# A change to a kernel

A Trainium2 kernel in Tile. Each change is traced through the code before it is run; then its result is given, and at the end why.

## The inputs

From the reference program:

~~~python
D_MODEL = 1024
BATCH = 1
SEQ = 1024
DEPTH = 4
GRID_W = 64
CTX_LEN = 256
N_MIXERS = 3
HEAD_DIM = 64
MIX_WIDTH = D_MODEL
A_HEADS = 16
A_KV_HEADS = 4
A_GROUP = A_HEADS // A_KV_HEADS
A_IN = A_HEADS * HEAD_DIM + 2 * A_KV_HEADS * HEAD_DIM + MIX_WIDTH
B_HEADS = MIX_WIDTH // HEAD_DIM
WIN_H = 8
WIN_W = 16
B_IN = 3 * B_HEADS * HEAD_DIM + MIX_WIDTH
C_HEADS = MIX_WIDTH // (2 * HEAD_DIM)
C_V_DIM = 2 * HEAD_DIM
C_IN = 2 * C_HEADS * 2 * HEAD_DIM + C_HEADS * C_V_DIM + MIX_WIDTH
N_A = (DEPTH + 2) // 3
N_B = (DEPTH + 1) // 3
N_C = DEPTH // 3
Q_BLOCK = 128
QB_ROWS = Q_BLOCK // GRID_W
ROPE_BASE = 10000.0
EPS = 1e-6
NEG_INF = -1e30
kernel_name = "hybrid_dit_interleaved_gqa_na_diff"
_drawn_inputs = setup_inputs
def setup_inputs(seed: int = 0) -> dict:
    key = jax.random.key(seed)
    ks = jax.random.split(key, 28)
    f32 = jnp.float32
    def nrm(k, shape, scale):
        return jax.random.normal(k, shape, f32) * scale
    def gain(k, shape):
        return 1.0 + 0.02 * jax.random.normal(k, shape, f32)
    d_in = D_MODEL ** -0.5
    d_mix = MIX_WIDTH ** -0.5
    return {
        "x": nrm(ks[0], (BATCH, SEQ, D_MODEL), 1.0),
        "c": nrm(ks[1], (BATCH, D_MODEL), 1.0),
        "ctx": nrm(ks[2], (BATCH, CTX_LEN, D_MODEL), 1.0),
        "c_ctx": nrm(ks[3], (D_MODEL,), 1.0),
        "norm_g": gain(ks[4], (DEPTH, D_MODEL)),
        "ada_w": nrm(ks[5], (DEPTH, D_MODEL, 3 * D_MODEL), 0.5 * d_in),
        "ada_b": nrm(ks[6], (DEPTH, 3 * D_MODEL), 0.01),
        "a_w_in": nrm(ks[7], (N_A, D_MODEL, A_IN), d_in),
        "a_q_g": gain(ks[8], (N_A, HEAD_DIM)),
        "a_k_g": gain(ks[9], (N_A, HEAD_DIM)),
        "a_w_out": nrm(ks[10], (N_A, MIX_WIDTH, D_MODEL), d_mix),
        "b_w_in": nrm(ks[11], (N_B, D_MODEL, B_IN), d_in),
        "b_q_g": gain(ks[12], (N_B, HEAD_DIM)),
        "b_k_g": gain(ks[13], (N_B, HEAD_DIM)),
        "b_rpb": nrm(ks[14], (N_B, B_HEADS, 2 * WIN_H - 1, 2 * WIN_W - 1), 0.1),
        "b_w_out": nrm(ks[15], (N_B, MIX_WIDTH, D_MODEL), d_mix),
        "c_w_in": nrm(ks[16], (N_C, D_MODEL, C_IN), d_in),
        "c_q_g": gain(ks[17], (N_C, HEAD_DIM)),
        "c_k_g": gain(ks[18], (N_C, HEAD_DIM)),
        "c_lam_q1": nrm(ks[19], (N_C, HEAD_DIM), 0.1),
        "c_lam_k1": nrm(ks[20], (N_C, HEAD_DIM), 0.1),
        "c_lam_q2": nrm(ks[21], (N_C, HEAD_DIM), 0.1),
        "c_lam_k2": nrm(ks[22], (N_C, HEAD_DIM), 0.1),
        "c_subln_g": gain(ks[23], (N_C, C_V_DIM)),
        "c_w_out": nrm(ks[24], (N_C, MIX_WIDTH, D_MODEL), d_mix),
    }
def setup_inputs(seed=0):
    import zlib
    import numpy as np
    out = dict(_drawn_inputs(seed))
    spreads = {}
    factors = {'norm_g': 8.0,
     'ada_b': 7.758,
     'a_q_g': 8.0,
     'a_k_g': 8.0,
     'b_q_g': 8.0,
     'b_k_g': 8.0,
     'b_rpb': 8.0,
     'c_q_g': 8.0,
     'c_k_g': 8.0,
     'c_lam_q1': 8.0,
     'c_lam_k1': 8.0,
     'c_lam_q2': 8.0,
     'c_lam_k2': 8.0,
     'c_subln_g': 8.0}
    for name, (base, spread) in spreads.items():
        noise = np.random.default_rng([zlib.crc32(name.encode()), seed]).standard_normal(out[name].shape)
        drawn = base * np.exp(spread * noise) if base else spread * noise
        out[name] = __import__('jax').numpy.asarray(drawn.astype(out[name].dtype))
    for name, factor in factors.items():
        out[name] = (out[name] * factor).astype(out[name].dtype)
    return out
~~~

## The kernel

This version passes the check below. Parts that the changes do not touch are left out, as marked.

~~~python
import math
from contextlib import ExitStack
import numpy as np
import concourse.bass as bass
import concourse.tile as tile
from concourse import mybir
from concourse.masks import make_identity
from concourse._compat import with_exitstack
F32 = mybir.dt.float32
F32R = mybir.dt.float32r
BF16 = mybir.dt.bfloat16
AF = mybir.ActivationFunctionType
ALU = mybir.AluOpType
AX = mybir.AxisListType
PSUM = bass.MemoryType.PSUM
DRAM = bass.MemoryType.DRAM
P = 128
D = 1024
KT = D // P
SEQ = 1024
CTX = 256
TOK = SEQ + CTX
HD = 64
GRID_W = 64
ROWS = SEQ // GRID_W
WIN_H, WIN_W = 8, 16
DEPTH = 4
EPS = 1e-6
ROPE_BASE = 10000.0
GROUPS = ((0, 4), (4, 4), (8, 2))
RPAD = 136
RLEN = 768
COLS = ((0, 24), (8, 32), (24, 32), (40, 24))
TSPAN = 480
def shape_constants():
# ... lines 36 to 43 left out
    rope = np.stack([np.tile(cos, (1, 4)), np.tile(sin, (1, 4))]).astype(np.float32)
    row, col = t // GRID_W, t % GRID_W
    cs = np.clip(col - WIN_W // 2, 0, GRID_W - WIN_W)
    rs = np.clip(row - WIN_H // 2, 0, ROWS - WIN_H)
    nc_, nr_ = GRID_W - WIN_W + 1, ROWS - WIN_H + 1
    sel = np.zeros((nc_ + nr_, SEQ), np.float32)
    pen = np.full((nc_ + nr_ + 1, TOK), -1e30, np.float32)
    for i in range(nc_):
        sel[i] = cs == i
# ... lines 53 to 59 left out
    sel = np.stack([sel, sel[:, order]])
    pen = np.stack([pen, np.concatenate([pen[:, order], pen[:, SEQ:]], 1)])
# ... lines 62 to 68 left out
def hl(scr):
    return [(scr, 0, False), (scr, 1, False)]
NSEL = (GRID_W - WIN_W + 1) + (ROWS - WIN_H + 1)
class Net:
    def __init__(self, ctx, tc, ins, out, depth):
        self.tc, self.nc, self.ins, self.out, self.depth = tc, tc.nc, ins, out, depth
        nc = self.nc
        self.sb = ctx.enter_context(tc.tile_pool(name="sb", bufs=1))
        self.ps = ctx.enter_context(tc.tile_pool(name="ps", bufs=1, space=PSUM))
        self.dr = ctx.enter_context(tc.tile_pool(name="dr", bufs=1, space=DRAM))
        self.n = 0
        self.consts()
    WHOLES, HALVES = 42, 12
    def uid(self, s):
        self.n += 1
        return f"{s}_{self.n}"
    def slot(self, shape, dt=F32, name="g"):
        w = int(np.prod(shape[1:]))
        assert w <= 1024
        if w <= 512:
            t = self.sb.tile([P, 512], dt, tag="h", name=self.uid(name), bufs=self.HALVES)
        else:
            t = self.sb.tile([P, 1024], dt, tag="g", name=self.uid(name), bufs=self.WHOLES)
        t = t[: shape[0], :w]
        if len(shape) == 3:
            t = t.rearrange("p (a b) -> p a b", b=shape[2])
        elif len(shape) == 4:
            t = t.rearrange("p (a b c) -> p a b c", b=shape[2], c=shape[3])
        return t
    def small(self, shape, tag, bufs, dt=F32):
        return self.sb.tile(shape, dt, tag=tag, name=self.uid(tag), bufs=bufs)
    def pa(self, name="pa"):
        return self.ps.tile([P, 1024], F32, tag="pa", name=self.uid(name), bufs=3)
    def pb(self, name="pb"):
        return self.ps.tile([P, 512], F32, tag="pb", name=self.uid(name), bufs=2)
    def dram(self, shape, dt=F32, name="d"):
        n = self.uid(name)
        return self.dr.tile(shape, dt, tag=n, name=n, bufs=1)
    def dma(self, out, in_):
        if out.dtype == F32R:
            out = out.bitcast(F32)
        if in_.dtype == F32R:
            in_ = in_.bitcast(F32)
        self.nc.sync.dma_start(out, in_)
    def round_act(self, out, in_, scale=1.0):
        self.nc.scalar.activation(out, in_, AF.Copy, scale=scale)
    def round_pool(self, out, in_):
        self.nc.gpsimd.tensor_scalar(out=out, in0=in_, scalar1=1.0, scalar2=0.0, op0=ALU.mult, op1=ALU.add)
    def sub(self, out, a, b):
        self.nc.vector.tensor_tensor(out, a, b, op=ALU.subtract)
    def rsqrt(self, ss, n, scale, extra=None):
        nc = self.nc
        r = self.small([P, 16], "rstd", 6)[:, :n]
        if extra is None:
            nc.gpsimd.tensor_scalar(out=r, in0=ss, scalar1=scale, scalar2=EPS, op0=ALU.mult, op1=ALU.add)
        else:
            nc.gpsimd.tensor_tensor(extra, extra, extra, op=ALU.mult)
            nc.gpsimd.tensor_scalar(out=extra, in0=extra, scalar1=EPS, scalar2=0.0, op0=ALU.mult, op1=ALU.add)
            nc.gpsimd.tensor_scalar(out=r, in0=ss, scalar1=scale, scalar2=0.0, op0=ALU.mult, op1=ALU.add)
            nc.gpsimd.tensor_tensor(r, r, extra, op=ALU.add)
        nc.gpsimd.tensor_tensor(r, r, self.mhalf[:, :n], op=ALU.pow)
        return r
    def consts(self):
        nc, sb, ins = self.nc, self.sb, self.ins
        c = lambda shape, name, dt=F32: sb.tile(shape, dt, tag=name, name=name, bufs=1)
# ... lines 134 to 159 left out
    def ada_steps(self, l, parts=(0, 1, 2)):
        nc, ins = self.nc, self.ins
# ... lines 162 to 165 left out
        st = {}
        def load(part, k):
            w = self.slot([P, D], name="adaw")
            self.dma(w, ins["ada_w"][l, k * P : (k + 1) * P, part * D : (part + 1) * D])
            st[part, k] = w
        def mult(part, ks):
            if ks[0] == 0:
                st["acc"] = self.pa("ada")
            for h in range(2):
                for k in ks:
# ... lines 176 to 183 left out
                    )
        def rows(part):
            st["rows"] = self.slot([P, D], name="adar")
            nc.scalar.activation(st["rows"], st["acc"], AF.Copy)
            self.dma(st["rows"][2:3], ins["ada_b"][l : l + 1, part * D : (part + 1) * D])
# ... lines 189 to 222 left out
            def step(i=i):
                if i < len(todo):
                    for k in range(4):
                        load(todo[i][0], todo[i][1] * 4 + k)
                if i:
                    p, h = todo[i - 1]
                    mult(p, [h * 4 + k for k in range(4)])
# ... lines 230 to 235 left out
    def new_h(self):
        self.h = {}
    def norm_rows(self, xn, x):
        nc = self.nc
        junk = self.small([P, D], "junk", 1, BF16)
        ss = self.small([P, 16], "ss", 4)[:, :1]
        nc.scalar.activation(junk, x, AF.Square, accum_out=ss)
        nc.vector.tensor_scalar_mul(xn, x, self.rsqrt(ss, 1, 1.0 / D))
    def transposed(self, xn):
        pt = self.pa("xT")
        for k in range(KT):
            self.nc.tensor.transpose(pt[:, k * P : (k + 1) * P], xn[:, k * P : (k + 1) * P], self.ident)
        return pt.rearrange("p (k c) -> p k c", c=P)
# ... lines 249 to 278 left out
    def h_op(self, which, t, k):
        o = (t % 2) * P
        return self.h[t // 2, k // 4][which][:, k % 4, o : o + P]
    def weight_steps(self, w, c0, width):
        n = 1024 // width
        parts = []
        def step(a):
            raw = self.slot([P, n, width], name="wraw")
            self.dma(raw, w[a * n * P : (a + 1) * n * P, c0 : c0 + width].rearrange("(k p) c -> p k c", p=P))
            hi = self.slot([P, n, width], F32R, "whi")
            lo = self.slot([P, n, width], F32R, "wlo")
            self.round_pool(hi, raw)
            self.sub(lo, raw, hi)
            parts.append((hi, lo))
        return (lambda which, k: parts[k // n][which][:, k % n, :]), [lambda a=a: step(a) for a in range(KT // n)]
    def weights(self, w, c0, width):
        f, steps = self.weight_steps(w, c0, width)
        for x in steps:
            x()
        return f
    PROD = ((0, 0), (0, 1), (1, 0))
# ... lines 300 to 302 left out
        ps = self.pa("proj").rearrange("p (t c) -> p t c", c=256)[:, :n, :]
# ... lines 304 to 318 left out
        ps = self.proj_tokens(wop, g).rearrange("p t (h d) -> p (t h) d", d=HD)
# ... lines 320 to 325 left out
        nc.vector.tensor_tensor(y, ps, rstd.unsqueeze(2).to_broadcast([P, m, HD]), op=ALU.mult)
# ... lines 327 to 355 left out
        hi = self.slot([P, 2, n * P], F32R, "qkhi")
        lo = self.slot([P, 2, n * P], F32R, "qklo")
# ... lines 358 to 379 left out
    def proj_v(self, wop, g, scr):
        t0, n = g
        ps = self.proj_tokens(wop, g)
        v = self.slot([P, n, 256], name="v")
        self.nc.scalar.activation(v, ps, AF.Copy)
        self.dma(scr[t0 * P : (t0 + n) * P, :].rearrange("(t p) c -> p t c", p=P), v)
    def proj_z_tokens(self, wop, g, scr, gain):
        t0, n = g
        ps = self.proj_tokens(wop, g)
        z = self.slot([P, n, 256], name="z")
        self.nc.scalar.activation(z, ps, AF.Silu)
        z3 = z.rearrange("p t (h d) -> p (t h) d", d=P)
        self.nc.gpsimd.tensor_tensor(z3, z3, gain.unsqueeze(1).to_broadcast([P, n * 2, P]), op=ALU.mult)
        self.dma(scr[t0 * P : (t0 + n) * P, :].rearrange("(t p) c -> p t c", p=P), z)
# ... lines 394 to 396 left out
        ps = self.pa("zT")
# ... lines 398 to 411 left out
    def run_blocks(self, w, blocks, lag=2):
        late = []
        nxt = self.first_w
        for i, (c0, steps) in enumerate(blocks):
            wop = nxt
            if i + 1 < len(blocks):
                nxt = self.weights(w, blocks[i + 1][0], 256)
            for f, args in steps:
                late.append(f(wop, *args()) if callable(args) else f(wop, *args))
                if len(late) > lag:
                    g = late.pop(0)
                    if g is not None:
                        g()
        for g in late:
            if g is not None:
                g()
    class Heads:
        def __init__(self, net, name, parts=2, w=TOK, swap=False):
            self.t = net.dram([4, parts, HD, w], F32R, name)
            self.parts, self.w, self.swap = parts, w, swap
        def ap(self, off, ap):
            return bass.AP(tensor=self.t.tensor, offset=self.t.offset + off, ap=ap)
        def at(self, i, part):
            if self.parts == 1:
                part = 0
            elif self.swap:
                part = 1 - part
            return (i * self.parts + part) * HD * self.w
        def write(self, part, b, t0, n):
            w = self.w
            return self.ap(self.at(2 * b, part) + t0, [[self.parts * HD * w, 2], [w, HD], [1, n]])
        def one(self, i, part, t0, n, heads=1):
            w = self.w
            ap = [[w, HD], [1, n]]
            if heads > 1:
                ap.insert(1, [self.parts * HD * w, heads])
            return self.ap(self.at(i, part) + t0, ap)
        def both(self, i, t0, n, heads=1):
            w = self.w
            ap = [[w, 2 * HD], [1, n]]
            if heads > 1:
                ap.insert(1, [2 * HD * w, heads])
            return self.ap(i * 2 * HD * w + t0, ap)
        def twice(self, i, part, t0, n):
            return self.ap(self.at(i, part) + t0, [[0, 2], [self.w, HD], [1, n]])
    def load_k(self, scr, i, n):
        nc = self.nc
        kc = self.slot([P, 2, n, CTX], F32R, "kc")
        self.dma(kc[:, 0], scr.both(i, SEQ, CTX, heads=n))
        self.dma(kc[0:HD, 1], scr.one(i, 0, SEQ, CTX, heads=n))
        nc.gpsimd.memset(kc[HD : HD + 1, 1].bitcast(F32), 1.0)
        out = []
        for h in range(n):
            k1 = self.slot([P, SEQ], F32R, "k1")
            k2 = self.slot([HD + 1, SEQ], F32R, "k2")
            self.dma(k1, scr.both(i + h, 0, SEQ))
            self.dma(k2[0:HD], scr.one(i + h, 0, 0, SEQ))
            nc.gpsimd.memset(k2[HD : HD + 1].bitcast(F32), 1.0)
            out.append(((k1, k2), kc[:, :, h, :]))
        return out
    @staticmethod
    def k_op(K, which, kt):
        lat, kc = K
        if kt < 8:
            return lat[which][:, kt * P : (kt + 1) * P]
        return kc[:, which, (kt - 8) * P : (kt - 7) * P]
    def load_q(self, scr, heads, t0, n):
        q1 = self.slot([P, 2, n], F32R, "q1")
        q2 = self.slot([HD + 1, 2, n], F32R, "q2")
        for hh, i in enumerate(heads):
            self.dma(q1[:, hh, :], scr.twice(i, 0, t0, n))
        self.dma(q2[0:HD], scr.one(heads[0], 1, t0, n, heads=2))
        return q1, q2
    def max_rows(self, M, n, dst, wide=False):
        nc = self.nc
        mm = self.small([P, 32], "mm", 2)[:, :n]
        nc.vector.tensor_reduce(out=mm, in_=M, axis=AX.X, op=ALU.max)
        pt = self.pa("mT") if wide else self.pb("mT")
        nc.tensor.transpose(pt[:n, :P], mm, self.ident)
        mr = self.small([32, P], "mr", 2, F32R)
        nc.scalar.activation(mr[:n], pt[:n, :P], AF.Copy, scale=-1.0)
        for d, lo, hi in dst:
            self.dma(d, mr[lo:hi])
    def split_out(self, og, scr, pair, t0, n):
        hi = self.slot([P, n], F32R, "oghi")
        lo = self.slot([P, n], F32R, "oglo")
        self.round_pool(hi, og)
        self.sub(lo, og, hi)
        for d, src in zip(scr, (hi, lo)):
            self.dma(d[:, pair, :n], src)
    def inverse(self, s, n):
        nc = self.nc
        r = self.slot([P, n], name="r0")
        nc.scalar.activation(r, s, AF.Ln)
        nc.scalar.activation(r, r, AF.Exp, scale=-1.0)
        nc.gpsimd.tensor_tensor(s, s, r, op=ALU.mult)
        nc.vector.scalar_tensor_tensor(out=r, in0=s, scalar=-2.0, in1=r, op0=ALU.add, op1=ALU.mult)
        return r
    class Unit:
        pass
    def softmax_unit(self, qscr, heads, Ks, vsrc, zscr, ogscr, pair, t0, n, kts, finish):
# ... lines 513 to 516 left out
        st = {}
        def load():
            st["q"] = self.load_q(qscr, heads, t0, n)
            st["K"] = Ks()
            st["M"] = self.small([P, 8, 2], "M", 2)
            st["v"] = vsrc()
        def max_lat(hh, qt):
            q1 = st["q"][0]
            ps = self.pa("sl")
            k1 = st["K"][hh][0][0]
            for c in range(2):
                nc.tensor.matmul(
                    ps[:, c * 512 : c * 512 + 512],
                    q1[:, hh, qt * P : (qt + 1) * P],
                    k1[:, c * 512 : c * 512 + 512],
                    start=True,
                    stop=True,
                )
            nc.vector.tensor_reduce(out=st["M"][:, hh * nq + qt, 0:1], in_=ps, axis=AX.X, op=ALU.max)
        def max_ctx(hh):
            q1 = st["q"][0]
            ps = self.pa("sc").rearrange("p (q k) -> p q k", k=CTX)
            kc = st["K"][hh][1]
            for qt in range(nq):
                nc.tensor.matmul(ps[:, qt, :], q1[:, hh, qt * P : (qt + 1) * P], kc[:, 0, :], start=True, stop=True)
            o = st["M"][:, hh * nq : (hh + 1) * nq, 1 if lat else 0]
            nc.vector.tensor_reduce(out=o, in_=ps[:, :nq, :], axis=AX.X, op=ALU.max)
        def rows():
            q2 = st["q"][1]
            d = q2[HD : HD + 1].rearrange("o h q -> o (h q)")
            self.max_rows(st["M"][:, : 2 * nq, : 2 if lat else 1], 2 * nq, [(d, 0, 2 * nq)])
        def scores(j, kt):
# ... lines 549 to 553 left out
            for hh in range(2):
                K = st["K"][hh]
# ... lines 556 to 562 left out
        u.load, u.rows = load, rows
        u.maxima = [lambda h=h, q=q: max_lat(h, q) for h in range(2) for q in range(nq)] if lat else []
        u.maxima += [lambda h=h: max_ctx(h) for h in range(2)]
        u.body, u.end = finish(st, scores, kts, n, nq, pair, t0, zscr, ogscr)
        return u
    def finish_chunk(self, o, accs, n, t0, zscr, ogscr, pair, wide=False):
        nc = self.nc
        sp = (self.pa("sum") if wide else self.pb("sum"))[:, :n]
        for a, acc in enumerate(accs):
            for hh in range(2):
                nc.tensor.matmul(
                    sp[hh * HD : (hh + 1) * HD, :],
                    self.ones[:, :HD],
                    acc[:, hh, :],
                    start=a == 0,
                    stop=a == len(accs) - 1,
                    tile_position=(0, hh * HD),
                )
        s = self.slot([P, n], name="s")
        nc.scalar.activation(s, sp, AF.Copy)
        z = self.slot([P, n], name="zl")
        self.dma(z, zscr[:, pair % 2, t0 : t0 + n])
        og = self.slot([P, n], name="og")
        nc.vector.tensor_tensor(og, o, z, op=ALU.mult)
        r = self.inverse(s, n)
        nc.vector.scalar_tensor_tensor(out=og, in0=og, scalar=-1.0, in1=r, op0=ALU.mult, op1=ALU.mult)
        self.split_out(og, ogscr, pair, t0, n)
    def finish_plain(self, st, scores, kts, n, nq, pair, t0, zscr, ogscr):
        nc = self.nc
        N = len(kts)
# ... lines 593 to 612 left out
        def body(j, kt):
            scores(j, kt)
            if j > 0:
                pv(j - 1, kts[j - 1])
            if j == N - 1:
                pv(j, kt)
        def end():
            accs = [st["acc", s] for s in range(2) if ("acc", s) in st]
            self.finish_chunk(st["o"], accs, n, t0, zscr, ogscr, pair)
        return [lambda j=j, kt=kt: body(j, kt) for j, kt in enumerate(kts)], end
    LEAD = 5
    def run_units(self, units, extra=()):
        pre = self.nc.scalar.preload_act_table_set("natural_log_exp_and_others")
        self.tc.keep_in_program_order(pre)
        ev = []
        t, prev = 0.0, 8.0
        for u in units:
            n = len(u.body)
            first = t - self.LEAD - prev
            ev.append((first - 6, u.load))
            if hasattr(u, "load2"):
                ev.append((t - self.LEAD - 2, u.load2))
            for i, m in enumerate(u.maxima):
                ev.append((first + prev * (i + 0.5) / len(u.maxima), m))
            ev.append((t - self.LEAD, u.rows))
            for i, b in enumerate(u.body):
                ev.append((t + i, b))
            ev.append((t + n + 0.5, u.end))
            t, prev = t + n, n
        for lo, hi, steps in extra:
            for i, x in enumerate(steps):
                ev.append((t * (lo + (hi - lo) * (i + 0.5) / len(steps)), x))
        for _, f in sorted(ev, key=lambda e: e[0]):
            f()
    def out_proj(self, l, wop, og, tiles):
# ... lines 648 to 650 left out
        self.new_h()
        new = {t: self.out[t * P : (t + 1) * P, :] if last else self.dram([P, D], name="xres") for t in tiles}
        def load(h, t):
            s = 0 if t < 8 else 1
            cs = slice(h * 512, h * 512 + 512)
            c, o = (t // 4, (t % 4) * P) if t < 8 else (2, (t - 8) * P)
            ot = []
            for w_ in range(2):
                a = self.slot([P, 8, P], F32R, "ogt")
                self.dma(a, og[c][w_][:, :, o : o + P])
                ot.append(a)
            if s not in gts:
                gts[s] = self.slot([P, D], name="gt")
                self.dma(gts[s], self.gate[l][s])
            if h == 0 or last:
                full = x = self.slot([P, 512], name="xo")
            else:
                full = self.slot([P, D], name="xo")
                self.dma(full[:, :512], new[t][:, :512])
                x = full[:, cs]
            self.dma(x, self.xres[t][:, cs])
            return ot, full, x
# ... lines 673 to 703 left out
    def first_block(self, l):
        kind, j = l % 3, l // 3
        return (self.ins[("a_w_in", "b_w_in", "c_w_in")[kind]][j], 1024, 256)
# ... lines 707 to 709 left out
        self.dma(gb, bass.AP(tensor=g.tensor, offset=g.offset, ap=[[0, P], [1, HD]]))
# ... lines 711 to 728 left out
    def layer_a(self, l, j, need_ctx, extra):
        ins = self.ins
# ... lines 731 to 739 left out
        def q_args(b, g):
            if not qtab:
                qtab.append(self.rope_tables(qg))
            return (g, hl(qscr[b])) + qtab[0]
        blocks = [(1024, [(self.proj_qk, (g, hl(kscr)) + ktab) for g in GROUPS])]
        blocks.append((1280, [(self.proj_v, (g, vscr)) for g in GROUPS]))
# ... lines 746 to 754 left out
        def vload():
            if not vt:
                for t0, n in GROUPS:
                    s = self.slot([P, n, 256], name="vl")
                    self.dma(s, vscr[t0 * P : (t0 + n) * P, :].rearrange("(t p) c -> p t c", p=P))
                    vt.append(s)
        cache = {}
        units = []
        def kget(g):
            if g not in cache:
                cache[g] = self.load_k(kscr, g, 1)
            return cache[g] * 2
        for g in range(4):
            def vsrc(g=g):
                vload()
                return lambda hh, kt: vt[kt // 4][:, kt % 4, g * HD : (g + 1) * HD]
            todo = [(c * 512, 512, list(range(10)), pr, og[c]) for c in range(2) for pr in range(2)]
            if need_ctx:
                todo += [(SEQ, CTX, [8, 9], pr, og[2]) for pr in range(2)]
            for t0, n, kts, pr, o in todo:
                units.append(
# ... lines 776 to 782 left out
    def bias_tables(self, rpb):
        nc = self.nc
        nh = rpb.shape[0]
        fwd = self.slot([nh, RLEN], name="rpbf")
        nc.vector.memset(fwd, 0.0)
        self.dma(
            fwd[:, RPAD : RPAD + 480].rearrange("h (r c) -> h r c", c=32)[:, :, 0:31], rpb
        )
        nc.vector.tensor_scalar_mul(fwd, fwd, HD**0.5)
        rev = self.slot([nh, RLEN], name="rpbr")
        nc.vector.tensor_copy(rev, fwd[:, ::-1])
        out = []
        for a in (fwd, rev):
            d = self.dram([nh, RLEN], name="rpb")
            self.dma(d, a)
            out.append(d)
        return out
    def load_bias(self, dst, tabs, h, i):
        d = tabs[1 - i]
        o = (RLEN - RPAD - 32 * 3 - 7 - TSPAN, RPAD + 32 * 10 + 23 + 1 - TSPAN)[i]
        self.dma(
            dst, bass.AP(tensor=d.tensor, offset=d.offset + h * RLEN + o, ap=[[32, 8], [1, 16], [1, TSPAN]])
        )
    MROW = HD + NSEL
    def unit_b(self, q, k, i0, tabs, h0, vsrc, zscr, ogs, pair, need_ctx):
        nc = self.nc
        u = self.Unit()
        st = {}
        R = self.MROW
        SC = HD**-0.5
        grid = lambda a: a.rearrange("p (r c) -> p r c", c=GRID_W)
        NM = 20 if need_ctx else 16
        def load():
            for hh in range(2):
                q2t = self.slot([R, SEQ], F32R, "q2t")
                self.dma(q2t[0:HD], q["t"].one(i0 + hh, 0, 0, SEQ))
                self.dma(q2t[HD:R], self.sel[1])
                k2n = self.slot([R, SEQ], F32R, "k2n")
                self.dma(k2n[0:HD], k["n"].one(i0 + hh, 0, 0, SEQ))
                self.dma(k2n[HD:R], self.pen[0, :NSEL, :SEQ])
                st["max", hh] = (q2t, k2n)
            c = self.slot([P, 4, CTX], F32R, "kc")
            self.dma(c[:, 0:2, :], k["t"].both(i0, SEQ, CTX, heads=2))
            self.dma(c[0:HD, 2:4, :], k["t"].one(i0, 0, SEQ, CTX, heads=2))
            for hh in range(2):
                self.dma(c[HD : R + 1, 2 + hh, :], self.pen[0, :, SEQ:])
            st["c"] = c
            st["T"] = []
            for i in range(2):
                T = self.slot([P, 2, TSPAN], name="bias")
                for hh in range(2):
                    self.load_bias(T[:, hh, :], tabs, h0 + hh, i)
                st["T"].append(T.rearrange("p h (r c) -> p h r c", c=32)[:, :, ::-1, ::-1])
            if need_ctx:
                qc = self.slot([P, 4, CTX], F32R, "qc")
                self.dma(qc[:, 0:2, :], q["n"].both(i0, SEQ, CTX, heads=2))
                self.dma(qc[0:HD, 2:4, :], q["n"].one(i0, 0, SEQ, CTX, heads=2))
                for hh in range(2):
                    self.dma(qc[HD:R, 2 + hh, :], self.sel[0, :, :CTX])
                st["qc"] = qc
            st["M"] = self.small([P, 20, 2], "Mb", 2)
        def load2():
            for hh in range(2):
                q1 = self.slot([P, SEQ], F32R, "q1")
                self.dma(q1, q["n"].both(i0 + hh, 0, SEQ))
                q2 = self.slot([R + 1, SEQ], F32R, "q2")
                self.dma(q2[0:HD], q["n"].one(i0 + hh, 0, 0, SEQ))
                self.dma(q2[HD:R], self.sel[0])
                k1 = self.slot([P, SEQ], F32R, "k1")
                self.dma(k1, k["t"].both(i0 + hh, 0, SEQ))
                k2 = self.slot([R + 1, SEQ], F32R, "k2")
                self.dma(k2[0:HD], k["t"].one(i0 + hh, 0, 0, SEQ))
                self.dma(k2[HD : R + 1], self.pen[1, :, :SEQ])
                st["h", hh] = (q1, q2, k1, k2)
            st["v"] = vsrc()
        def max_lat(j, half):
            r0, nr = (0, 11) if half == 0 else (4, 12)
            c0, ncol = COLS[j]
            qt = half * 4 + j
            n = nr * ncol
            ps = self.pa("sl").rearrange("p (h n) -> p h n", h=2)
            for hh in range(2):
                q2t, k2n = st["max", hh]
                nc.tensor.matmul(
                    ps[:, hh, :n],
                    q2t[:, qt * P : (qt + 1) * P],
                    grid(k2n)[:, r0 : r0 + nr, c0 : c0 + ncol],
                    start=True,
                    stop=True,
                )
            for hh in range(2):
                T = st["T"][0][:, hh, r0 - half * 8 + 4 :, c0 - j * 16 + 8 :][:, :nr, :ncol]
                junk = self.small([P, 384], "sj", 2)[:, :n].rearrange("p (r c) -> p r c", c=ncol)
                nc.vector.tensor_tensor_reduce(
                    out=junk, in0=ps[:, hh, :n].rearrange("p (r c) -> p r c", c=ncol), in1=T, scale=1.0,
                    scalar=-3e38, op0=ALU.add, op1=ALU.max, accum_out=st["M"][:, hh * 8 + j * 2 + half, 0:1],
                )
        def max_ctx(hh, half):
            ps = self.pa("sc").rearrange("p (q k) -> p q k", k=CTX)
            for j in range(2):
                for a in range(2):
                    qt = a * 4 + half * 2 + j
                    nc.tensor.matmul(
                        ps[:, j * 2 + a, :], st["max", hh][0][:, qt * P : (qt + 1) * P], st["c"][0:R, 2 + hh, :],
                        start=True, stop=True,
                    )
            o = st["M"][:, hh * 8 + half * 4 : hh * 8 + half * 4 + 4, 1]
            nc.vector.tensor_reduce(out=o, in_=ps, axis=AX.X, op=ALU.max)
        def max_cq():
            ps = self.pa("sc").rearrange("p (q k) -> p q k", k=CTX)
            for hh in range(2):
                for i in range(2):
                    nc.tensor.matmul(
                        ps[:, hh * 2 + i, :], st["qc"][0:R, 2 + hh, i * P : (i + 1) * P], st["c"][0:R, 2 + hh, :],
                        start=True, stop=True,
                    )
            nc.vector.tensor_reduce(out=st["M"][:, 16:20, 0], in_=ps, axis=AX.X, op=ALU.max)
            nc.vector.tensor_copy(st["M"][:, 16:20, 1], st["M"][:, 16:20, 0])
        def rows():
            dst = []
            for hh in range(2):
                q2 = grid(st["h", hh][1][R : R + 1])
                for j in range(4):
                    i = hh * 8 + j * 2
                    dst.append((q2[:, :, j * 16 : j * 16 + 16], i, i + 2))
            if need_ctx:
                dst.append((st["qc"][R : R + 1, 2:4, :].rearrange("o h q -> o (h q)"), 16, 20))
            self.max_rows(st["M"][:, :NM, :], NM, dst, wide=True)
        def cq(kt):
            ps = self.pa("st").rearrange("p (h q) -> p h q", q=CTX)
            ks = slice(kt * P, (kt + 1) * P)
            for hh in range(2):
                nc.tensor.matmul(ps[:, hh, :], st["c"][:, hh, ks], st["qc"][:, hh, :], start=True, stop=False)
                nc.tensor.matmul(
                    ps[:, hh, :], st["c"][0 : R + 1, 2 + hh, ks], st["qc"][0 : R + 1, 2 + hh, :], start=False, stop=True
                )
            p = self.slot([P, 2, CTX], name="p")
            nc.scalar.activation(p, ps[:, 0:2, :], AF.Exp, scale=SC)
            st["cq", kt] = p
        def cq_end():
            o = self.pa("oc")[:, :CTX]
            for kt in range(2):
                for hh in range(2):
                    nc.tensor.matmul(
                        o[hh * HD : (hh + 1) * HD, :], st["v"](hh, 8 + kt), st["cq", kt][:, hh, :],
                        start=kt == 0, stop=kt == 1, tile_position=(0, hh * HD),
                    )
            self.finish_chunk(o, [st["cq", 0], st["cq", 1]], CTX, SEQ, zscr, ogs[2], pair, wide=True)
        def scores_ctx(kt, chunk):
            ps = self.pa("st").rearrange("p (h q) -> p h q", h=2)
            ks, cs = slice(kt * P, (kt + 1) * P), slice(chunk * 512, chunk * 512 + 512)
            for hh in range(2):
                q1, q2 = st["h", hh][:2]
                nc.tensor.matmul(ps[:, hh, :], st["c"][:, hh, ks], q1[:, cs], start=True, stop=False)
                nc.tensor.matmul(ps[:, hh, :], st["c"][0 : R + 1, 2 + hh, ks], q2[:, cs], start=False, stop=True)
            p = self.slot([P, 2, 512], name="p")
            nc.scalar.activation(p, ps, AF.Exp, scale=SC)
            st["pc", kt, chunk] = p
        def pv_ctx(chunk):
            o = st["o", chunk] = self.pb("o")
            for kt in range(2):
                for hh in range(2):
                    nc.tensor.matmul(
                        o[hh * HD : (hh + 1) * HD, :], st["v"](hh, 8 + kt), st["pc", kt, chunk][:, hh, :],
                        start=kt == 0, stop=False, tile_position=(0, hh * HD), skip_group_check=True,
                    )
            a = st["acc", chunk] = st["pc", 0, chunk]
            nc.gpsimd.tensor_tensor(a, a, st["pc", 1, chunk], op=ALU.add)
        def geom(half, j):
            r0, nr = (0, 12) if half == 0 else (5, 11)
            return (r0, nr) + COLS[j]
        def scores_lat(half, j):
            r0, nr, c0, ncol = geom(half, j)
            n = nr * ncol
            ps = self.pa("st").rearrange("p (h q) -> p h q", h=2)[:, :, :n]
            ks = slice((half * 4 + j) * P, (half * 4 + j + 1) * P)
            for hh in range(2):
                q1, q2, k1, k2 = st["h", hh]
                qs = lambda a: grid(a)[:, r0 : r0 + nr, c0 : c0 + ncol]
                nc.tensor.matmul(ps[:, hh, :], k1[:, ks], qs(q1), start=True, stop=False)
                nc.tensor.matmul(ps[:, hh, :], k2[:, ks], qs(q2), start=False, stop=True)
            T = st["T"][1][:, :, r0 - half * 8 + 3 :, c0 - j * 16 + 8 :][:, :, :nr, :ncol]
            p = self.slot([P, 2, nr, ncol], name="p")
            nc.vector.tensor_tensor(p, ps.rearrange("p h (r c) -> p h r c", c=ncol), T, op=ALU.add)
            nc.scalar.activation(p, p, AF.Exp, scale=SC)
            st["pl"] = p
        def pv_lat(half, j):
            r0, nr, c0, ncol = geom(half, j)
            p = st["pl"]
            for b in range(2):
                a, z = max(r0, b * 8), min(r0 + nr, b * 8 + 8)
                for hh in range(2):
                    nc.tensor.matmul(
                        grid(st["o", b][hh * HD : (hh + 1) * HD, :])[:, a - b * 8 : z - b * 8, c0 : c0 + ncol],
                        st["v"](hh, ("t", half * 4 + j)),
                        p[:, hh, a - r0 : z - r0, :],
                        start=False, stop=True, tile_position=(0, hh * HD), skip_group_check=True,
                    )
                acc = st["acc", b].rearrange("p h (r c) -> p h r c", c=GRID_W)
                acc = acc[:, :, a - b * 8 : z - b * 8, c0 : c0 + ncol]
                nc.gpsimd.tensor_tensor(acc, acc, p[:, :, a - r0 : z - r0, :], op=ALU.add)
        def end():
            for b in range(2):
                self.finish_chunk(st["o", b], [st["acc", b]], 512, b * 512, zscr, ogs[b], pair, wide=True)
        u.load, u.load2, u.rows, u.end = load, load2, rows, end
        u.maxima = [lambda j=j, h=h: max_lat(j, h) for j in range(4) for h in range(2)]
        u.maxima += [lambda h=h, a=a: max_ctx(h, a) for h in range(2) for a in range(2)]
        u.body = []
        if need_ctx:
            u.maxima.append(max_cq)
            u.body += [lambda: cq(0), lambda: (cq(1), cq_end())]
        lat = [(a, j) for a in range(2) for j in range(4)]
        calls = [[lambda k=k, c=c: scores_ctx(k, c)] for c in range(2) for k in range(2)]
        calls[2].append(lambda: pv_ctx(0))
# ... lines 997 to 1003 left out
    def layer_b(self, l, j, need_ctx, extra):
        ins, nc = self.ins, self.nc
# ... lines 1006 to 1012 left out
        H = self.Heads
        kscr = [{"n": H(self, "kn", 1, SEQ), "t": H(self, "kt", swap=True)} for _ in range(4)]
        qscr = [{"n": H(self, "qn"), "t": H(self, "qt", 1, SEQ)} for _ in range(4)]
        kout = lambda d: [(d["n"], 0, False), (d["t"], 0, True), (d["t"], 1, True)]
        qout = lambda d: [(d["n"], 0, False), (d["n"], 1, False), (d["t"], 0, True)]
        vscr = [self.dram([TOK, 256], name="v") for _ in range(4)]
        zscr = [self.dram([P, 2, TOK], name="z") for _ in range(4)]
        blocks = []
        for b in range(4):
            blocks.append((1024 + b * 256, [(self.proj_qk, (g, kout(kscr[b]), None, gains[1])) for g in GROUPS]))
            blocks.append((b * 256, [(self.proj_qk, (g, qout(qscr[b]), None, gains[0])) for g in qgroups]))
            blocks.append((2048 + b * 256, [(self.proj_v, (g, vscr[b])) for g in GROUPS]))
        for b in range(4):
            blocks.append(
                (3072 + b * 256, [(self.proj_z_feats, (h, g, zscr[b])) for h in range(2) for g in qgroups])
            )
        self.run_blocks(w, blocks)
        og = [[self.dram([P, 8, 512], F32R, "og") for _ in range(2)] for _ in range(3)]
        self.sel = self.dram([2, NSEL, SEQ], F32R, "sel")
        self.pen = self.dram([2, NSEL + 1, TOK], F32R, "pen")
        for dst, src, w in ((self.sel, ins["sel"], SEQ), (self.pen, ins["pen"], TOK)):
            for o in range(2):
                for c0 in range(0, w, 1024):
                    n = min(1024, w - c0)
                    raw = self.slot([src.shape[1], n], name="raw")
                    self.dma(raw, src[o, :, c0 : c0 + n])
                    r = self.slot([src.shape[1], n], F32R, name="rawr")
                    nc.vector.tensor_copy(r, raw)
                    self.dma(dst[o, :, c0 : c0 + n], r)
        tabs = self.bias_tables(ins["b_rpb"][j])
        cache = {}
        def vget(b):
            if b not in cache:
                vt, vx = [], []
                for half in range(2):
                    s = self.slot([P, 4, 256], name="vl")
                    vt.append(s)
                    d = vscr[b]
                    for jj in range(4):
                        off = d.offset + (half * 8 * GRID_W + jj * 16) * 256
                        self.dma(
                            s[:, jj, :],
                            bass.AP(tensor=d.tensor, offset=off, ap=[[GRID_W * 256, 8], [256, 16], [1, 256]]),
                        )
                s = self.slot([P, 2, 256], name="vl")
                self.dma(s, vscr[b][SEQ:, :].rearrange("(t p) c -> p t c", p=P))
                cache[b] = (vt, s)
            return cache[b]
# ... lines 1061 to 1063 left out
                def vsrc(b=b, pr=pr):
                    vt, vc = vget(b)
                    def v(hh, kt):
                        c = slice((2 * pr + hh) * HD, (2 * pr + hh + 1) * HD)
                        if isinstance(kt, tuple):
                            return vt[kt[1] // 4][:, kt[1] % 4, c]
                        return vc[:, kt - 8, c]
                    return v
# ... lines 1072 to 1079 left out
        nc, ins = self.nc, self.ins
# ... lines 1081 to 1094 left out
    def finish_c(self, st, scores, kts, n, nq, pair, t0, zscr, ogscr):
        nc = self.nc
        N = len(kts)
        def body(j, kt):
# ... lines 1099 to 1108 left out
            else:
                a = st["acc", side]
                eng.tensor_tensor(a, a, p, op=ALU.add)
        def end():
            sp = self.pa("sum").rearrange("p (m q) -> p m q", m=2)[:, :, :n]
            for a in range(2):
                for m in range(2):
                    nc.tensor.matmul(
                        sp[:, m, :], self.ones, st["acc", a][:, m, :], start=a == 0, stop=a == 1, skip_group_check=True
                    )
            s = self.slot([P, 2, n], name="s")
            nc.scalar.activation(s, sp, AF.Copy)
            r = self.slot([P, n], name="r0")
            nc.scalar.activation(r, s[:, 1, :], AF.Ln)
            nc.scalar.activation(r, r, AF.Exp, scale=-1.0)
            nc.gpsimd.tensor_tensor(s[:, 1, :], s[:, 1, :], r, op=ALU.mult)
            nc.vector.scalar_tensor_tensor(out=r, in0=s[:, 1, :], scalar=-2.0, in1=r, op0=ALU.add, op1=ALU.mult)
            nc.vector.scalar_tensor_tensor(
                out=r, in0=r, scalar=self.lam, in1=s[:, 0, :], op0=ALU.mult, op1=ALU.mult
            )
            st8 = self.pb("s0T").rearrange("p (q c) -> p q c", q=4)[:, :nq, :]
            for q in range(nq):
                nc.tensor.transpose(st8[:, q, :], s[:, 0, q * P : (q + 1) * P], self.ident)
            s0 = self.small([P, 16], "s0", 4)[:, :nq]
            nc.vector.tensor_copy(s0, st8[:, :, 0])
            o = self.pb("o").rearrange("p (q d) -> p q d", d=P)[:, :nq, :]
            for j, kt in enumerate(kts):
                p = st["p", j]
                eng = nc.gpsimd if j % 2 else nc.vector
                eng.tensor_tensor(p[:, 1, :], p[:, 1, :], r, op=ALU.mult)
                eng.tensor_tensor(p[:, 0, :], p[:, 0, :], p[:, 1, :], op=ALU.add)
                for q in range(nq):
                    nc.tensor.matmul(
                        o[:, q, :], p[:, 0, q * P : (q + 1) * P], st["v"](kt), start=j == 0 and q == 0, stop=j == N - 1, skip_group_check=True
                    )
            sq = self.slot([P, nq, P], name="sq")
            nc.scalar.activation(sq, o, AF.Square)
            ss = self.small([P, 16], "ss", 4)[:, :nq]
            nc.vector.tensor_reduce(out=ss, in_=sq, axis=AX.X, op=ALU.add)
            rstd = self.rsqrt(ss, nq, 1.0 / P, extra=s0)
            y = self.slot([P, nq, P], name="y")
            nc.vector.tensor_tensor(y, o, rstd.unsqueeze(2).to_broadcast([P, nq, P]), op=ALU.mult)
            z = self.slot([P, nq, P], name="zl")
            self.dma(
                z,
                zscr[t0 : t0 + n, (pair % 2) * P : (pair % 2 + 1) * P].rearrange("(q p) d -> p q d", p=P),
            )
            nc.gpsimd.tensor_tensor(y, y, z, op=ALU.mult)
            pt = self.pb("oT")[:, :n]
            for q in range(nq):
                nc.tensor.transpose(pt[:, q * P : (q + 1) * P], y[:, q, :], self.ident)
            hi = self.slot([P, n], F32R, "oghi")
            lo = self.slot([P, n], F32R, "oglo")
            self.round_act(hi, pt)
            self.sub(lo, pt, hi)
            for d, src in zip(ogscr, (hi, lo)):
                self.dma(d[:, pair, :n], src)
        return [lambda j=j, kt=kt: body(j, kt) for j, kt in enumerate(kts)], end
    def layer_c(self, l, j, need_ctx, extra):
        ins, nc = self.ins, self.nc
# ... lines 1169 to 1173 left out
        self.dma(sg, bass.AP(tensor=g.tensor, offset=g.offset + j * P, ap=[[0, P], [1, P]]))
# ... lines 1175 to 1181 left out
        def q_args(b, g):
            if not qtab:
                qtab.append(self.rope_tables(ins["c_q_g"][j : j + 1]))
            return (g, hl(qscr[b])) + qtab[0]
# ... lines 1186 to 1199 left out
        def kget(b, i):
            if (b, i) not in kc:
                kc[b, i] = self.load_k(kscr[b], i, 2)
            return kc[b, i]
        def vget(b):
            if b not in vc:
                vc[b] = []
                for t0, n in GROUPS:
                    s = self.slot([P, n, 256], name="vl")
                    self.dma(s, vscr[b][t0 * P : (t0 + n) * P, :].rearrange("(t p) c -> p t c", p=P))
                    vc[b].append(s)
            return vc[b]
# ... lines 1212 to 1214 left out
                def vsrc(b=b, pr=pr):
                    vt = vget(b)
                    return lambda kt: vt[kt // 4][:, kt % 4, pr * P : (pr + 1) * P]
# ... lines 1218 to 1230 left out
        ins, depth = self.ins, self.depth
# ... lines 1232 to 1269 left out
def build(ctx: ExitStack, tc: tile.TileContext, ins, out, depth=DEPTH):
    Net(ctx, tc, ins, out, depth).run()
_INS = [
# ... lines 1273 to 1277 left out
def kernel(**inputs):
# ... lines 1279 to 1285 left out
    for n, a in feeds.items():
        arrays[f"in_{n}_dram"] = a
        args[n] = nc.dram_tensor(f"in_{n}_dram", a.shape, mybir.dt.from_np(a.dtype), kind="ExternalInput").ap()
    out = nc.dram_tensor("out_0_dram", (SEQ, D), F32, kind="ExternalOutput").ap()
# ... lines 1290 to 1294 left out
~~~

## The check

Each version is built for the chip and then run in the instruction-level simulator with its race detector on. The run must end, and the outputs must be finite and agree with the reference within bounds. A version can fail by a data race, a semaphore race, a deadlock, NaN or inf, wrong values, a read of memory that it has not written, or a refusal by the build. The simulator fills memory that was never written with NaN and refuses most reads of bytes that still belong to an earlier tile. Tile gives a tile its slot at its first write; tiles of one tag take their slots in the order in which the code first writes them, while other ready work may be reordered; a deadlock over slots is found when the kernel is built.

## Change 1, to the kernel above

~~~diff
--- before.py
+++ after.py
@@ -491,7 +491,7 @@
         mr = self.small([32, P], "mr", 2, F32R)
         nc.scalar.activation(mr[:n], pt[:n, :P], AF.Copy, scale=-1.0)
         for d, lo, hi in dst:
-            self.dma(d, mr[lo:hi])
+            nc.sync.dma_start(d.bitcast(F32), mr[lo:hi].bitcast(F32))
     def split_out(self, og, scr, pair, t0, n):
         hi = self.slot([P, n], F32R, "oghi")
         lo = self.slot([P, n], F32R, "oglo")
@@ -804,6 +804,27 @@
             dst, bass.AP(tensor=d.tensor, offset=d.offset + h * RLEN + o, ap=[[32, 8], [1, 16], [1, TSPAN]])
         )
     MROW = HD + NSEL
+    def window_tiles(self):
+        nc, R = self.nc, self.MROW
+        self.sel_c = self.dram([NSEL, CTX], F32R, "sel")
+        self.pen_c = self.dram([NSEL + 1, CTX], F32R, "pen")
+        def fill(dst, src):
+            raw = self.slot([P, src.shape[1]], name="raw")
+            self.dma(raw[HD : HD + src.shape[0]], src)
+            for d in dst:
+                nc.vector.tensor_copy(d[HD : HD + src.shape[0]], raw[HD : HD + src.shape[0]])
+        new = lambda n: self.slot([P, SEQ], F32R, n)
+        self.win_max = [(new("q2t"), new("k2n")) for _ in range(2)]
+        self.win = [[(new("q2"), new("k2")) for _ in range(2)] for _ in range(2)]
+        sel, pen = self.ins["sel"], self.ins["pen"]
+        fill([a for a, _ in self.win_max], sel[1])
+        fill([b for _, b in self.win_max], pen[0, :NSEL, :SEQ])
+        fill([a for w in self.win for a, _ in w], sel[0])
+        fill([b for w in self.win for _, b in w], pen[1, :, :SEQ])
+        for d, src in ((self.sel_c, sel[0, :, :CTX]), (self.pen_c, pen[0, :, SEQ:])):
+            t = self.slot([P, CTX], F32R, "rawr")
+            fill([t], src)
+            self.dma(d, t[HD : HD + src.shape[0]])
     def unit_b(self, q, k, i0, tabs, h0, vsrc, zscr, ogs, pair, need_ctx):
         nc = self.nc
         u = self.Unit()
@@ -814,18 +835,15 @@
         NM = 20 if need_ctx else 16
         def load():
             for hh in range(2):
-                q2t = self.slot([R, SEQ], F32R, "q2t")
+                q2t, k2n = self.win_max[hh]
                 self.dma(q2t[0:HD], q["t"].one(i0 + hh, 0, 0, SEQ))
-                self.dma(q2t[HD:R], self.sel[1])
-                k2n = self.slot([R, SEQ], F32R, "k2n")
                 self.dma(k2n[0:HD], k["n"].one(i0 + hh, 0, 0, SEQ))
-                self.dma(k2n[HD:R], self.pen[0, :NSEL, :SEQ])
                 st["max", hh] = (q2t, k2n)
             c = self.slot([P, 4, CTX], F32R, "kc")
             self.dma(c[:, 0:2, :], k["t"].both(i0, SEQ, CTX, heads=2))
             self.dma(c[0:HD, 2:4, :], k["t"].one(i0, 0, SEQ, CTX, heads=2))
             for hh in range(2):
-                self.dma(c[HD : R + 1, 2 + hh, :], self.pen[0, :, SEQ:])
+                self.dma(c[HD : R + 1, 2 + hh, :], self.pen_c)
             st["c"] = c
             st["T"] = []
             for i in range(2):
@@ -838,21 +856,18 @@
                 self.dma(qc[:, 0:2, :], q["n"].both(i0, SEQ, CTX, heads=2))
                 self.dma(qc[0:HD, 2:4, :], q["n"].one(i0, 0, SEQ, CTX, heads=2))
                 for hh in range(2):
-                    self.dma(qc[HD:R, 2 + hh, :], self.sel[0, :, :CTX])
+                    self.dma(qc[HD:R, 2 + hh, :], self.sel_c)
                 st["qc"] = qc
             st["M"] = self.small([P, 20, 2], "Mb", 2)
         def load2():
             for hh in range(2):
                 q1 = self.slot([P, SEQ], F32R, "q1")
                 self.dma(q1, q["n"].both(i0 + hh, 0, SEQ))
-                q2 = self.slot([R + 1, SEQ], F32R, "q2")
-                self.dma(q2[0:HD], q["n"].one(i0 + hh, 0, 0, SEQ))
-                self.dma(q2[HD:R], self.sel[0])
                 k1 = self.slot([P, SEQ], F32R, "k1")
                 self.dma(k1, k["t"].both(i0 + hh, 0, SEQ))
-                k2 = self.slot([R + 1, SEQ], F32R, "k2")
+                q2, k2 = self.win[pair % 2][hh]
+                self.dma(q2[0:HD], q["n"].one(i0 + hh, 0, 0, SEQ))
                 self.dma(k2[0:HD], k["t"].one(i0 + hh, 0, 0, SEQ))
-                self.dma(k2[HD : R + 1], self.pen[1, :, :SEQ])
                 st["h", hh] = (q1, q2, k1, k2)
             st["v"] = vsrc()
         def max_lat(j, half):
@@ -865,8 +880,8 @@
                 q2t, k2n = st["max", hh]
                 nc.tensor.matmul(
                     ps[:, hh, :n],
-                    q2t[:, qt * P : (qt + 1) * P],
-                    grid(k2n)[:, r0 : r0 + nr, c0 : c0 + ncol],
+                    q2t[0:R, qt * P : (qt + 1) * P],
+                    grid(k2n)[0:R, r0 : r0 + nr, c0 : c0 + ncol],
                     start=True,
                     stop=True,
                 )
@@ -883,7 +898,7 @@
                 for a in range(2):
                     qt = a * 4 + half * 2 + j
                     nc.tensor.matmul(
-                        ps[:, j * 2 + a, :], st["max", hh][0][:, qt * P : (qt + 1) * P], st["c"][0:R, 2 + hh, :],
+                        ps[:, j * 2 + a, :], st["max", hh][0][0:R, qt * P : (qt + 1) * P], st["c"][0:R, 2 + hh, :],
                         start=True, stop=True,
                     )
             o = st["M"][:, hh * 8 + half * 4 : hh * 8 + half * 4 + 4, 1]
@@ -934,7 +949,9 @@
             for hh in range(2):
                 q1, q2 = st["h", hh][:2]
                 nc.tensor.matmul(ps[:, hh, :], st["c"][:, hh, ks], q1[:, cs], start=True, stop=False)
-                nc.tensor.matmul(ps[:, hh, :], st["c"][0 : R + 1, 2 + hh, ks], q2[:, cs], start=False, stop=True)
+                nc.tensor.matmul(
+                    ps[:, hh, :], st["c"][0 : R + 1, 2 + hh, ks], q2[0 : R + 1, cs], start=False, stop=True
+                )
             p = self.slot([P, 2, 512], name="p")
             nc.scalar.activation(p, ps, AF.Exp, scale=SC)
             st["pc", kt, chunk] = p
@@ -960,7 +977,7 @@
                 q1, q2, k1, k2 = st["h", hh]
                 qs = lambda a: grid(a)[:, r0 : r0 + nr, c0 : c0 + ncol]
                 nc.tensor.matmul(ps[:, hh, :], k1[:, ks], qs(q1), start=True, stop=False)
-                nc.tensor.matmul(ps[:, hh, :], k2[:, ks], qs(q2), start=False, stop=True)
+                nc.tensor.matmul(ps[:, hh, :], k2[0 : R + 1, ks], qs(q2[0 : R + 1]), start=False, stop=True)
             T = st["T"][1][:, :, r0 - half * 8 + 3 :, c0 - j * 16 + 8 :][:, :, :nr, :ncol]
             p = self.slot([P, 2, nr, ncol], name="p")
             nc.vector.tensor_tensor(p, ps.rearrange("p h (r c) -> p h r c", c=ncol), T, op=ALU.add)
@@ -1028,17 +1045,7 @@
             )
         self.run_blocks(w, blocks)
         og = [[self.dram([P, 8, 512], F32R, "og") for _ in range(2)] for _ in range(3)]
-        self.sel = self.dram([2, NSEL, SEQ], F32R, "sel")
-        self.pen = self.dram([2, NSEL + 1, TOK], F32R, "pen")
-        for dst, src, w in ((self.sel, ins["sel"], SEQ), (self.pen, ins["pen"], TOK)):
-            for o in range(2):
-                for c0 in range(0, w, 1024):
-                    n = min(1024, w - c0)
-                    raw = self.slot([src.shape[1], n], name="raw")
-                    self.dma(raw, src[o, :, c0 : c0 + n])
-                    r = self.slot([src.shape[1], n], F32R, name="rawr")
-                    nc.vector.tensor_copy(r, raw)
-                    self.dma(dst[o, :, c0 : c0 + n], r)
+        self.window_tiles()
         tabs = self.bias_tables(ins["b_rpb"][j])
         cache = {}
         def vget(b):
~~~

### Trace

1. The diff, in its order.
 - `max_rows`: the last DMA is written out with both bitcasts instead of through `self.dma`.
 - New `window_tiles`: two DRAM tiles `sel_c` and `pen_c`, plus twelve `[P, SEQ]` F32R tiles of tag "g": `win_max` (2 pairs, indexed by `hh`) and `win` (2 sets of 2 pairs). Rows from HD up are filled by a DMA into `raw` and a VectorE copy.
 - `load`: `q2t, k2n` come from `win_max[hh]`; only rows 0:64 are written. The context rows come from `pen_c` and `sel_c`.
 - `load2`: `q2, k2` come from `self.win[pair % 2][hh]`; only rows 0:64 are written.
 - `max_lat`, `max_ctx`, `scores_ctx`, `scores_lat`: operands are cut to `0:R` or `0 : R + 1`.
 - `layer_b`: the DRAM copies of sel and pen go; `self.window_tiles()` stands in their place.

2. `max_rows`. The old helper bitcasts F32R on either side. `mr` is F32R and every printed `d` is a slice of an F32R tile (`q2`, `qc`), so the new line issues the same transfer on the same queue. It is a rewording.

3. Row numbers. NSEL = (64-16+1) + (16-8+1) = 49 + 9 = 58, so R = 64 + 58 = 122. sel has 58 rows and fills rows 64..121. `pen[0, :NSEL, :SEQ]` also fills 64..121. `pen[1, :, :SEQ]` has 59 rows and fills 64..122. Rows 123..127 of all twelve tiles stay unwritten. Does any matmul read them? `max_lat` and `max_ctx` read `0:R`; `scores_ctx` reads `q2[0 : R + 1, cs]`; `scores_lat` reads `k2[0 : R + 1, ks]` and `qs(q2[0 : R + 1])`. Row 122 of `q2` comes from `rows()` through `dst.append((q2[:, :, j * 16 : j * 16 + 16], i, i + 2))`, four column groups covering all 64 columns of both halves. No unwritten byte is read.

4. Legality of the fill. `nc.vector.tensor_copy(d[HD : HD + src.shape[0]], raw[HD : HD + src.shape[0]])` starts at partition 64 on both sides, 58 or 59 partitions, one SBUF input, F32 in and F32R out, as the removed copy had. The context fill uses `[P, 256]`, tag "h". `self.dma(d, t[HD : HD + src.shape[0]])` moves 58 or 59 rows into matching DRAM shapes. Nothing here breaks a rule.

5. Slots. The twelve tiles stay live through the layer, out of 42 of tag "g". Formerly each unit took four such tiles in `load` and four in `load2`, and neighbouring units overlapped, so up to sixteen could be live. Twelve fixed ones do not raise that peak. No cycle over slots appears in the printed lines.

6. Reuse of `win`. Set `pair % 2` returns two units later if consecutive units have alternating pairs; the unit loop of `layer_b` (lines 1061 to 1063 and 1072 to 1079) is left out. With that order, a unit starting at t ends its body at t+n, and the second next unit's `load2` is placed at t+2n-5-2 = t+2n-7, for equal n. The printed body holds two context steps plus steps for eight lattice tiles when `need_ctx`; the assembly of the rest is left out. For n of 8 or more, the overwrite follows the last `scores_lat`. Two sets are enough there.

7. Reuse of `win_max`. There is one set for all units: `q2t, k2n = self.win_max[hh]`. Is a unit's last maximum traced before the next unit's `load`? Take `run_units`: `first = t - self.LEAD - prev`, `ev.append((first - 6, u.load))`, and maxima at `first + prev * (i + 0.5) / len(u.maxima)`. For a unit starting at t with preceding length prev, the maxima lie between t-5-prev and t-5. The next unit has start t+n and prev = n, so its first is t+n-5-n = t-5 and its `load` sits at t-11. That holds for any n.

8. By hand for unit 0: t = 0, prev = 8, first = -13, load at -19. With `need_ctx` there are 8 + 4 + 1 = 13 maxima, at -13 + 8(i+0.5)/13: i=0 at -12.69, i=1 at -12.08, i=2 at -11.46, i=3 at -10.85, i=12 at -5.31. Unit 1's `load` is at -11. So the code emits three maxima of unit 0, then unit 1's DMAs into `q2t[0:HD]` and `k2n[0:HD]`, then maxima 3 to 12. Without `max_cq`, 12 maxima give the same cut at i=3 (-10.67). In a middle unit the last six time units of maxima lie behind the next `load`. Only the last unit has no successor and escapes.

9. Does Tile undo this? It derives dependencies from the traced order. The DMA waits for the three earlier reads, and the later matmuls wait for the DMA. Everything is ordered, so there is no race, but maxima 3 to 11 of unit 0 use unit 1's queries, and its keys in `max_lat`. `max_ctx` pairs unit 1's `q2t` with unit 0's own `st["c"]`. `max_cq` reads `qc` and `c` only and is spared.

10. Is a wrong maximum harmless? The row only shifts the softmax exponent, and numerator and sum share the shift. So a small error cancels and F would not arise from it. The size decides. `b_q_g` and `b_k_g` are about 8 after the factor; q and k are normalised per head by `rstd`. A raw dot over 64 dimensions then spreads by about 8·8·sqrt(64) = 512, and `SC` = 1/8 makes that 64 per logit. A row maximum over some hundred keys varies by roughly 25 between heads, so the difference of two heads' maxima varies by about 35. These are estimates, as the projection lines are partly left out.

11. Float32 exp overflows beyond about 88, some 2.5 of those deviations. Over 1024 queries, 16 heads and most of the maxima, many rows pass it. Overflow: `AF.Exp` gives inf, the sum is inf, and in `inverse` Ln gives inf, exp(-inf) gives 0, and `s * r` is inf·0 = NaN. Too large a maximum underflows every probability: the sum is 0, Ln gives -inf, `r` is inf, and 0·inf is NaN again. Both signs end in NaN.

12. Weighing. Rows, shapes, slots and the `win` pair hold. The single-buffered `win_max` is overwritten at t-11 while its unit's maxima run to t-5, on every schedule, since the traced order fixes it. Ordered accesses rule out a race report. With gains of 8 the misfit shift should leave float32's range, so the forecast is inf or NaN, with merely wrong values as the lesser alternative.

Verdict before the run: it produces NaN or inf (chance of passing: 6 in 100).

### Result

The version produced NaN or inf.

~~~text
NonfiniteError: dt.float32@st_2086_13609_set:[[1024, 128], [1, 1024]]_acted has 3 nonfinite elements, 0.002288818359375%
~~~

## Trying a fix

Steps 7 and 8 found it: `load` refills the single `win_max` set too early. The message's 3 nonfinite elements lie in a 128 by 1024 float32 activation output, likely `p` of `scores_ctx`, overflowed by step 11's shift. The refill must follow the previous unit's last maximum.

~~~diff
--- before.py
+++ after.py
@@ -836,8 +836,5 @@
         def load():
             for hh in range(2):
-                q2t, k2n = self.win_max[hh]
-                self.dma(q2t[0:HD], q["t"].one(i0 + hh, 0, 0, SEQ))
-                self.dma(k2n[0:HD], k["n"].one(i0 + hh, 0, 0, SEQ))
-                st["max", hh] = (q2t, k2n)
+                st["max", hh] = self.win_max[hh]
             c = self.slot([P, 4, CTX], F32R, "kc")
             self.dma(c[:, 0:2, :], k["t"].both(i0, SEQ, CTX, heads=2))
@@ -872,4 +869,9 @@
             st["v"] = vsrc()
         def max_lat(j, half):
+            if j == 0 and half == 0:
+                for hh in range(2):
+                    q2t, k2n = st["max", hh]
+                    self.dma(q2t[0:HD], q["t"].one(i0 + hh, 0, 0, SEQ))
+                    self.dma(k2n[0:HD], k["n"].one(i0 + hh, 0, 0, SEQ))
             r0, nr = (0, 11) if half == 0 else (4, 12)
             c0, ncol = COLS[j]
~~~

`max_lat(0, 0)` is first in `u.maxima`. The next unit's first maximum falls after t-5, and the current unit's last one before it, so each refill follows every read of the old rows. No tile is added, so the slot count stays as built. The remaining risk is `win`: its reuse rests on left-out lines giving consecutive units alternating `pair`. A wrong order there could still give wrong values, but it looks unlikely. Chance of passing: 88 in 100.

The patched version passed the check.

The run confirms that refilling inside `max_lat(0, 0)` cures the fault in the simulator; it was not tried on a chip. The cost is the early prefetch: the four transfers now wait for the previous unit's last reads, directly ahead of the first maximum. A second `win_max` set chosen by `pair % 2` could keep it, if there is room for four more "g" tiles; that was not run. That consecutive units alternate `pair` stays a guess at left-out lines, though the values agreed.

## Why change 1 failed

The rule comes from the code: a tile set shared by successive units may be rewritten only after the earlier unit's last read in traced order. Before the change, each unit's `self.slot([R, SEQ], F32R, "q2t")` and its "k2n" twin took fresh slots, which Tile frees only after their last reader, so an early `load` was harmless. A chip would receive the same wrong maxima (not run there).

The trace in hindsight. Steps 7 and 8 decided it, and their recount holds. The result settles the doubt in step 10, whether a misfit maximum leaves float32's range: 3 elements did. Step 11 followed inf on to `inverse`, but the message stops earlier, at an activation of an `st` tile; its underflow branch and "many rows" are not shown by this run. Steps 10 and 11 rested on estimated spreads over partly left-out projections, and step 6 on an unseen unit loop. The patched version left `win` as it was and passed, so the run gives step 6 no contradiction and shows no second fault.

To carry over. When per-unit tiles become one shared set in a software-pipelined event list, compute the next unit's write time against the earlier unit's last read time; the tracker orders accesses as traced and cannot restore overwritten values.
